# Separate layer-norm sum buffers for the two norms of a layer, with the statistics and the reciprocal-deviation step issued later in the dense schedule of phase B

A Trainium2 kernel in raw Bass for eight cores, reviewed for correctness before it was run.

## The reference

~~~python
import jax, jax.numpy as jnp
from jax import lax
import numpy as np
D_MODEL = 1024
BATCH = 8
SEQ = 8192
DEPTH = 2
HEAD_DIM = 64
SWA_Q_HEADS = 8
SWA_KV_HEADS = 2
SWA_WINDOW = 128
FOX_HEADS = 8
BLOCK = 128
D_FF = 2816
CONV_WIDTH = 3
LN_EPS = 1e-5
NEG_INF = -1e30
FOX_GATE_BIAS_INIT = 3.0
DEEPNORM_ALPHA = (2 * DEPTH) ** 0.25
DEEPNORM_BETA = (8 * DEPTH) ** -0.25
SWA_Q = SWA_Q_HEADS * HEAD_DIM
SWA_KV = SWA_KV_HEADS * HEAD_DIM
FOX_W = FOX_HEADS * HEAD_DIM
SPLIT_SIZES = (SWA_Q, SWA_KV, SWA_KV, FOX_W, FOX_W, FOX_W, FOX_HEADS, D_MODEL, D_MODEL)
N_IN = SWA_Q + 2 * SWA_KV + 3 * FOX_W + FOX_HEADS + 2 * D_MODEL
kernel_name = "hybrid_swa_sink_fox_gated_convffn_deepnorm"
def layer_norm(x, g, b):
    xf = x.astype(jnp.float32)
    mu = jnp.mean(xf, axis=-1, keepdims=True)
    var = jnp.mean(jnp.square(xf - mu), axis=-1, keepdims=True)
    y = (xf - mu) * lax.rsqrt(var + LN_EPS) * g.astype(jnp.float32) + b.astype(jnp.float32)
    return y.astype(x.dtype)
def alibi_slopes(n_heads):
    return jnp.asarray(2.0 ** (-8.0 * np.arange(1, n_heads + 1) / n_heads), dtype=jnp.float32)
def swa_sink_attention(q, k, v, sinks):
    B, S, Hq, d = q.shape
    Hkv = k.shape[2]
    G = Hq // Hkv
    nb = S // BLOCK
    qb = q.reshape(B, nb, BLOCK, Hkv, G, d)
    kb = k.reshape(B, nb, BLOCK, Hkv, d)
    vb = v.reshape(B, nb, BLOCK, Hkv, d)
    def with_prev(t):
        prev = jnp.pad(t, ((0, 0), (1, 0), (0, 0), (0, 0), (0, 0)))[:, :-1]
        return jnp.concatenate([prev, t], axis=2)
    kw, vw = with_prev(kb), with_prev(vb)
    scores = jnp.einsum('bnqhgd,bnkhd->bnhgqk', qb, kw).astype(jnp.float32) * (d ** -0.5)
    q_pos = jnp.arange(BLOCK)[:, None] + BLOCK
    k_pos = jnp.arange(2 * BLOCK)[None, :]
    dist = q_pos - k_pos
    valid = (dist >= 0) & (dist < SWA_WINDOW)
    blk = jnp.arange(nb)[:, None, None]
    valid = valid[None] & ((k_pos[None] >= BLOCK) | (blk > 0))
    slopes = alibi_slopes(Hq).reshape(Hkv, G)
    alibi = -slopes[:, :, None, None] * dist.astype(jnp.float32)[None, None]
    scores = scores + alibi[None, None]
    scores = jnp.where(valid[None, :, None, None], scores, NEG_INF)
    sink = jnp.broadcast_to(sinks.astype(jnp.float32).reshape(Hkv, G)[None, None, :, :, None, None],
                            scores.shape[:-1] + (1,))
    probs = jax.nn.softmax(jnp.concatenate([scores, sink], axis=-1), axis=-1)[..., :-1]
    out = jnp.einsum('bnhgqk,bnkhd->bnqhgd', probs.astype(v.dtype), vw)
    return out.reshape(B, S, Hq * d)
def forgetting_attention(q, k, v, log_f):
    B, S, H, d = q.shape
    nb = S // BLOCK
    c = jnp.cumsum(log_f, axis=1)
    c_k = jnp.transpose(c, (0, 2, 1))
    qb = jnp.transpose(q.reshape(B, nb, BLOCK, H, d), (1, 0, 2, 3, 4))
    cq = jnp.transpose(c.reshape(B, nb, BLOCK, H), (1, 0, 3, 2))
    k_pos = jnp.arange(S)
    scale = d ** -0.5
    def one_block(args):
        q_blk, c_blk, i = args
        s = jnp.einsum('bqhd,bkhd->bhqk', q_blk, k).astype(jnp.float32) * scale
        s = s + c_blk[..., None] - c_k[:, :, None, :]
        q_pos = i * BLOCK + jnp.arange(BLOCK)
        mask = k_pos[None, :] <= q_pos[:, None]
        s = jnp.where(mask[None, None], s, NEG_INF)
        p = jax.nn.softmax(s, axis=-1)
        return jnp.einsum('bhqk,bkhd->bqhd', p.astype(v.dtype), v)
    out = lax.map(one_block, (qb, cq, jnp.arange(nb)))
    return jnp.transpose(out, (1, 0, 2, 3, 4)).reshape(B, S, H * d)
def token_mixer(h, w_in, b_in, sinks, w_proj_a, w_proj_b, w_out):
    B, S, _ = h.shape
    z = h @ w_in + b_in
    idx = [int(i) for i in np.cumsum(SPLIT_SIZES)[:-1]]
    q_a, k_a, v_a, q_b, k_b, v_b, f_logit, g_a, g_b = jnp.split(z, idx, axis=-1)
    y_a = swa_sink_attention(q_a.reshape(B, S, SWA_Q_HEADS, HEAD_DIM),
                             k_a.reshape(B, S, SWA_KV_HEADS, HEAD_DIM),
                             v_a.reshape(B, S, SWA_KV_HEADS, HEAD_DIM), sinks) @ w_proj_a
    log_f = jax.nn.log_sigmoid(f_logit.astype(jnp.float32))
    y_b = forgetting_attention(q_b.reshape(B, S, FOX_HEADS, HEAD_DIM),
                               k_b.reshape(B, S, FOX_HEADS, HEAD_DIM),
                               v_b.reshape(B, S, FOX_HEADS, HEAD_DIM), log_f) @ w_proj_b
    merged = jax.nn.sigmoid(g_a) * y_a + jax.nn.sigmoid(g_b) * y_b
    return merged @ w_out
def conv_gated_ffn(h, w_ffn_in, conv_w, conv_b, w_ffn_out):
    S = h.shape[1]
    gate, up = jnp.split(h @ w_ffn_in, 2, axis=-1)
    gp = jnp.pad(gate, ((0, 0), (CONV_WIDTH - 1, 0), (0, 0)))
    conv = conv_b
    for j in range(CONV_WIDTH):
        conv = conv + conv_w[j] * gp[:, j:j + S]
    return (jax.nn.silu(conv) * up) @ w_ffn_out
def setup_inputs(seed: int = 0) -> dict:
    key = jax.random.key(seed)
    ks = jax.random.split(key, 16)
    f32 = jnp.float32
    L = DEPTH
    beta = DEEPNORM_BETA
    x = jax.random.normal(ks[0], (BATCH, SEQ, D_MODEL), f32)
    ln_mix_g = 1.0 + 0.02 * jax.random.normal(ks[1], (L, D_MODEL), f32)
    ln_mix_b = 0.02 * jax.random.normal(ks[2], (L, D_MODEL), f32)
    col_scale = np.ones((N_IN,), np.float32)
    va0 = SWA_Q + SWA_KV
    col_scale[va0:va0 + SWA_KV] = beta
    vb0 = SWA_Q + 2 * SWA_KV + 2 * FOX_W
    col_scale[vb0:vb0 + FOX_W] = beta
    w_in = jax.random.normal(ks[3], (L, D_MODEL, N_IN), f32) * (D_MODEL ** -0.5) * jnp.asarray(col_scale)
    bias_off = np.zeros((N_IN,), np.float32)
    f0 = SWA_Q + 2 * SWA_KV + 3 * FOX_W
    bias_off[f0:f0 + FOX_HEADS] = FOX_GATE_BIAS_INIT
    b_in = 0.02 * jax.random.normal(ks[4], (L, N_IN), f32) + jnp.asarray(bias_off)
    attn_sinks = 0.5 * jax.random.normal(ks[5], (L, SWA_Q_HEADS), f32)
    w_proj_a = jax.random.normal(ks[6], (L, SWA_Q, D_MODEL), f32) * (SWA_Q ** -0.5) * beta
    w_proj_b = jax.random.normal(ks[7], (L, FOX_W, D_MODEL), f32) * (FOX_W ** -0.5) * beta
    w_out = jax.random.normal(ks[8], (L, D_MODEL, D_MODEL), f32) * (D_MODEL ** -0.5) * beta
    ln_ffn_g = 1.0 + 0.02 * jax.random.normal(ks[9], (L, D_MODEL), f32)
    ln_ffn_b = 0.02 * jax.random.normal(ks[10], (L, D_MODEL), f32)
    w_ffn_in = jax.random.normal(ks[11], (L, D_MODEL, 2 * D_FF), f32) * (D_MODEL ** -0.5) * beta
    conv_w = jax.random.normal(ks[12], (L, CONV_WIDTH, D_FF), f32) * (CONV_WIDTH ** -0.5)
    conv_b = 0.02 * jax.random.normal(ks[13], (L, D_FF), f32)
    w_ffn_out = jax.random.normal(ks[14], (L, D_FF, D_MODEL), f32) * (D_FF ** -0.5) * beta
    return {"x": x, "ln_mix_g": ln_mix_g, "ln_mix_b": ln_mix_b, "w_in": w_in, "b_in": b_in,
            "attn_sinks": attn_sinks, "w_proj_a": w_proj_a, "w_proj_b": w_proj_b, "w_out": w_out,
            "ln_ffn_g": ln_ffn_g, "ln_ffn_b": ln_ffn_b, "w_ffn_in": w_ffn_in, "conv_w": conv_w,
            "conv_b": conv_b, "w_ffn_out": w_ffn_out}
def reference(x, ln_mix_g, ln_mix_b, w_in, b_in, attn_sinks, w_proj_a, w_proj_b, w_out,
              ln_ffn_g, ln_ffn_b, w_ffn_in, conv_w, conv_b, w_ffn_out):
    h = x
    for l in range(DEPTH):
        mix = token_mixer(h, w_in[l], b_in[l], attn_sinks[l], w_proj_a[l], w_proj_b[l], w_out[l])
        h = layer_norm(DEEPNORM_ALPHA * h + mix, ln_mix_g[l], ln_mix_b[l])
        ffn = conv_gated_ffn(h, w_ffn_in[l], conv_w[l], conv_b[l], w_ffn_out[l])
        h = layer_norm(DEEPNORM_ALPHA * h + ffn, ln_ffn_g[l], ln_ffn_b[l])
    return h
~~~

## The kernel before

This version passed the check below.

Parts that the change does not touch are left out, as marked.

~~~python
from collections import deque
from contextlib import ExitStack
import numpy as np
import concourse.bass as bass
import concourse.mybir as mybir
from concourse.bass_utils import run_bass_kernel_spmd
F32 = mybir.dt.float32
BF16 = mybir.dt.bfloat16
AF = mybir.ActivationFunctionType
ALU = mybir.AluOpType
D = 1024
S = 8192
DEPTH = 2
TT = 512
KC = 8
DFF = 2816
FC = DFF // 128
ALPHA = float((2 * DEPTH) ** 0.25)
EPS = 1e-5
CT = 2
WUNIT = 1024
NWU = 13
O_QA, O_KA, O_VA, O_QB, O_KB, O_VB, O_F, O_GA, O_GB = 0, 512, 640, 768, 1280, 1792, 2304, 2312, 3336
class SemObj:
    def __init__(self, nc, name):
        self.cm = nc.semaphore(name)
# ... lines 27 to 62 left out
def build_program():
    NT = S // TT
    NB = S // 128
    nc = bass.Bass("TRN2", target_bir_lowering=False)
    def din(name, shape, dt=F32):
        return nc.dram_tensor(name, list(shape), dt, kind="ExternalInput").ap()
    def dscr(name, shape, dt):
        return nc.dram_tensor(name, list(shape), dt, kind="Internal").ap()
# ... lines 71 to 88 left out
    outT = nc.dram_tensor("outT", [NT, 128, KC, TT], F32, kind="ExternalOutput").ap()
    HB = [dscr(f"HB{l}", [NT, 128, KC, TT], BF16) for l in range(DEPTH)]
# ... lines 91 to 93 left out
    WPOST = dscr("WPOST", [DEPTH, KC, 128, 24 * 128], BF16)
    WO = dscr("WO", [DEPTH, KC, 128, 8 * 128], BF16)
    WF = dscr("WF", [DEPTH, 2 * FC, 128, 8 * 128], BF16)
    WFO = dscr("WFO", [DEPTH, KC, 128, FC * 128], BF16)
    QBP = dscr("QBP", [NT, 128, 4, TT], BF16)
    KBP = dscr("KBP", [8, 128, NT, 256], BF16)
    VBP = dscr("VBP", [8, 128, NB, 128], BF16)
    VRP = dscr("VRP", [8, 128, NB, 128], BF16)
    KP = dscr("KP", [8, 3, S], BF16)
    QP = dscr("QP", [8, 3, S], BF16)
    ED = dscr("ED", [8, S], F32)
    OAT = dscr("OAT", [NT, 128, 4, TT], BF16)
    PE = Eng(nc, nc.tensor, "pe")
    ACT = Eng(nc, nc.scalar, "act")
    DVE = Eng(nc, nc.vector, "dve")
    POOL = Eng(nc, nc.gpsimd, "pool")
    SP = Eng(nc, nc.sync, "sp")
    ENGS = [PE, ACT, DVE, POOL, SP]
# ... lines 112 to 123 left out
    T_ = lambda name, shape, dt: top.enter_context(nc.sbuf_tensor(name, shape, dt))
# ... lines 125 to 131 left out
    CC = T_("CC", [128, NB, 8], F32)
    CR = T_("CR", [128, NT + 1, 8], F32)
# ... lines 134 to 144 left out
    WORDER = [4, 13, 0, 1, 2, 3, 5, 6, 7, 8, 9, 10, 11, 12]
# ... lines 146 to 195 left out
    def phase_a(l, second):
        with ExitStack() as es:
            A = lambda name, shape, dt: es.enter_context(nc.sbuf_tensor(uniq(name), shape, dt))
# ... lines 199 to 231 left out
            banks = Ring([es.enter_context(nc.psum_tensor(uniq(f"pa{i}"), [128, 512], F32)) for i in range(2)])
            sps = es.enter_context(nc.psum_tensor(uniq("pas"), [128, 2, 1024], F32))
            ssl = Ring([sps[:, 0, :], sps[:, 1, :]])
            o0 = es.enter_context(nc.psum_tensor(uniq("pao0"), [128, 512], F32))
            o1 = es.enter_context(nc.psum_tensor(uniq("pao1"), [128, 512], F32))
# ... lines 237 to 307 left out
            def stage_e(parts):
# ... lines 309 to 315 left out
                return out
            def stage_pv(n, parts, t_v):
                PE.wait(t_v, o_free[0], o_free[1])
                for ii, (pi, px, t_p, vt, kb) in enumerate(parts):
                    PE.wait(t_p)
# ... lines 321 to 325 left out
            def stage_n1(t_o):
# ... lines 327 to 339 left out
                ri, rt, rfree = recr.get()
                ACT.wait(t_l, rfree)
                t_r = ACT.sig(act(out=rt[:], in_=lt[:], func=AF.Exp, scale=-1.0))
                lnr.free[li] = t_r
                return ui, us, ri, rt, [t_c, t_r]
            def stage_n2(n, ui, us, ri, rt, t_r, oai, oat, oafree):
                b = n % 4
                qs = slice(b * 128, (b + 1) * 128)
                DVE.wait(t_r, oafree)
                t_n = DVE.sig(nc.vector.tensor_tensor(out=oat[:, :, qs], in0=us[:].rearrange("p (h q) -> p h q", h=4),
                                                      in1=rt[:].rearrange("p (h q) -> p h q", h=4), op=ALU.mult))
# ... lines 351 to 360 left out
            for T in range(NT):
# ... lines 362 to 424 left out
                zflat = zt[:].rearrange("p b h -> p (b h)")
                DVE.wait(t_v, c_prev[0])
                t_zm = DVE.sig(nc.vector.tensor_scalar(out=zm[:], in0=zflat, scalar1=0.0, scalar2=None, op0=ALU.min))
                DVE.wait(t_zm)
# ... lines 429 to 438 left out
                for b in range(4):
                    n = 4 * T + b
                    adds = stage_s(n, (kt, vt), kprv, qt, t_q)
                    for c2 in range(2):
# ... lines 443 to 509 left out
                        if b == 1 and c2 == 1:
# ... lines 511 to 518 left out
                            t_1 = DVE.sig(nc.vector.tensor_copy(out=kp[:, 0, :], in_=dtt[:]))
                            DVE.wait(t_1)
                            t_2 = DVE.sig(nc.vector.tensor_tensor(out=r1[:], in0=dtt[:], in1=kp[:, 0, :], op=ALU.subtract))
                            DVE.wait(t_2)
                            t_3 = DVE.sig(nc.vector.tensor_copy(out=kp[:, 1, :], in_=r1[:]))
                            DVE.wait(t_3)
# ... lines 525 to 542 left out
                    pend_pv = (n, parts_n, t_v, oai, oat, oafree)
                if l == 0 and T >= 1:
                    POOL.wait(t_mm)
                    for _ in range(per):
# ... lines 547 to 556 left out
            t_o = stage_pv(pn, parts, tv)
            while l == 0 and jobs:
                jobs.popleft()()
            SP.wait(t_mm, first_st, stores[("oa", 0)])
# ... lines 561 to 563 left out
    def phase_b(l):
# ... lines 565 to 588 left out
        def wfetch():
            while wnext[0] < len(wseq):
# ... lines 591 to 596 left out
                for u in range(a, a + units):
                    SP.wait(wfree[u])
                    wbusy[u] = True
                SP.wait(cast_tok[(key, l)])
                view = wring[:, a * WUNIT:a * WUNIT + cols]
# ... lines 602 to 617 left out
        for T in range(NT):
            for h in range(8):
                for t in range(0, T, CT):
                    chunks.append((h, t, min(CT, T - t), True))
                chunks.append((h, T, 1, False))
        ch_tok = {}
        ch_free = [None] * 4
# ... lines 625 to 684 left out
                load_pp(i)
            load_q(2)
            load_chunk(2)
            load_chunk(3)
        hb_tok = [None]
        hb_free = [None]
        oa_tok = [None]
        oa_free = [None]
        def load_hb(T):
            if T >= NT:
                return
            SP.wait(hb_free[0], oa_free[0])
            hb_tok[0] = SP.dma(hb[:], HB[l][T], so("pbhb"))
            oa_tok[0] = SP.dma(oab[:], OAT[T], so("pboa"))
        fox_start()
        load_hb(0)
        yield
        with ExitStack() as es:
            A = lambda name, shape, dt: es.enter_context(nc.sbuf_tensor(uniq(name), shape, dt))
            hbuf = [A(f"h{i}", [128, KC, TT], F32) for i in range(2)]
            ob = [A(f"ob{i}", [128, 4, TT], BF16) for i in range(2)]
            actb = A("actb", [128, FC, TT], BF16)
            gbr = Ring([A(f"gb{i}", [128, TT + 2], F32) for i in range(2)])
            tr = Ring([A(f"t{i}", [128, TT], F32) for i in range(3)])
            thr = Ring([A(f"th{i}", [128, TT], F32) for i in range(2)])
            sqr = Ring([A(f"sq{i}", [128, TT], F32) for i in range(2)])
            tmr = Ring([A(f"tm{i}", [128, TT], F32) for i in range(2)])
            acc_r = A("accr", [128, TT], F32)
            acc_q = A("accq", [128, TT], F32)
            mean_s = A("mean", [128, TT], F32)
            var_s = A("vars", [128, TT], F32)
            rstd_l = [A(f"rstd{i}", [128, TT], F32) for i in range(2)]
            nmr_l = [A(f"nmr{i}", [128, TT], F32) for i in range(2)]
            hst = Ring([A(f"hst{i}", [128, TT], BF16) for i in range(2)])
            halo = [A(f"halo{i}", [128, FC, 2], F32) for i in range(2)]
            bg = A("bg", [128, 16], F32)
            lnp = A("lnp", [128, 4, KC], F32)
            cwt = A("cwt", [128, 3, FC], F32)
            cbt = A("cbt", [128, FC], F32)
            pr = Ring([A(f"fp{i}", [128, 2, 2, TT], BF16) for i in range(2)])
            er = [A(f"fe{i}", [128, TT], F32) for i in range(2)]
            ua = [A(f"fu{i}", [128, TT], F32) for i in range(2)]
            rec = A("frec", [128, TT], F32)
            nu = A("fnu", [128, TT], F32)
            btr = [A(f"fbt{i}", [128, NT, 8], F32) for i in range(2)]
            sps = es.enter_context(nc.psum_tensor(uniq("fS"), [128, 2, 2, 512], F32))
            oX = [es.enter_context(nc.psum_tensor(uniq(f"fO{i}"), [128, 512], F32)) for i in range(2)]
            banks = Ring([es.enter_context(nc.psum_tensor(uniq(f"pb{i}"), [128, 512], F32)) for i in range(2)])
            so_b = so("pbb")
            SP.dma(bg[:], b_g[l], so_b)
            SP.dma(lnp[:], ln_in[l], so_b)
            SP.dma(cwt[:], cw_in[l], so_b)
            t_b = SP.dma(cbt[:], cb_in[l], so_b)
            nc.vector.memset(halo[0][:], 0.0)
            t_i = DVE.sig(nc.vector.memset(halo[1][:], 0.0))
            jobs = cast_jobs(l + 1) if l + 1 < DEPTH else deque()
            per = -(-len(jobs) // max(1, NT - 1))
            def bias(T):
                if T == 0 or T >= NT:
                    return
# ... lines 745 to 747 left out
            def fox_tile(T):
                bias(T + 1)
                bt = btr[T % 2]
                if T > 0:
# ... lines 752 to 761 left out
                def emit_s(ui):
# ... lines 763 to 773 left out
                    for u in range(2):
                        PE.wait(s_free[u])
                        for g in range(2):
                            ps = slice(64 * g, 64 * g + 64)
                            ins = mm(sps[:, u, g, cs[u][g]:TT], lhsT=kc[ps, tt, u, :], rhs=q[ps, cs[u][g]:TT], start=True, stop=off)
                        if off:
                            t_s[u] = PE.sig(ins)
                    if not off:
                        PE.wait(pp_tok[i])
                        ka, qa = kaug[i % 2], qaug[i % 2]
                        for u in range(2):
                            for g in range(2):
                                ps = slice(32 * g, 32 * g + 6)
                                c0 = cs[u][g]
                                mm(sps[:, u, g, c0:TT], lhsT=ka[ps, c0:c0 + 128], rhs=qa[ps, c0:TT], start=False, stop=False)
                        for u in range(2):
                            for g in range(2):
                                c0 = cs[u][g]
                                ins = mm(sps[:, u, g, c0:c0 + 128], lhsT=identb[:], rhs=negmb[:], start=False, stop=True)
                            t_s[u] = PE.sig(ins)
                        pp_free[i % 2] = t_s[1]
# ... lines 795 to 797 left out
                    for u in range(2):
                        ACT.wait(t_s[u], pfree)
                        if off:
                            t_p.append(ACT.sig(act(out=pb[:, u], in_=sps[:, u], func=AF.Exp, scale=0.125, bias=bt[:, t, h:h + 1])))
                        else:
                            for g in range(2):
                                c0 = cs[u][g]
                                ins = act(out=pb[:, u, g, c0:TT], in_=sps[:, u, g, c0:TT], func=AF.Exp, scale=0.125)
                            t_p.append(ACT.sig(ins))
                        s_free[u] = t_p[u]
                    if h == 7 and t == T - 1:
                        bt_free[T % 2] = t_p[1]
                    s_out[ui] = (pi, pb, t_p, cs)
                def emit_pv(ui):
# ... lines 812 to 823 left out
                    for u in range(2):
                        PE.wait(t_p[u])
                        for g in range(2):
                            c0 = cs[u][g]
                            ins = mm(o[:, c0:TT], lhsT=vc[:, tt, u + 2 * g, :], rhs=pb[:, u, g, c0:TT],
                                     start=(t == 0 or not off) and u == 0 and g == 0, stop=fin and u == 1 and g == 1)
                    t_o = PE.sig(ins)
                    pr.free[pi] = t_o
# ... lines 832 to 834 left out
                    x = h % 2
                    if off and fin:
                        DVE.wait(t_o, u_free[x], e_tok[i])
                        o_free[ot] = DVE.sig(nc.vector.tensor_tensor(out=ua[x][:], in0=o[:], in1=er[x][:], op=ALU.mult))
# ... lines 839 to 841 left out
                    if not off:
# ... lines 843 to 850 left out
                        else:
                            nc.vector.tensor_tensor(out=nu[xs, :], in0=o[0:64, :], in1=ua[x][0:64, :], op=ALU.add)
                            t_u = DVE.sig(nc.vector.tensor_tensor(out=rec[xs, :], in0=o[64:128, :], in1=ua[x][64:128, :], op=ALU.add))
                            u_free[x] = t_u
                        o_free[ot] = t_u
                        if x == 1:
                            norm(T, h // 2, t_u)
                def norm(T, p, t_u):
# ... lines 859 to 868 left out
                    for q in range(4):
                        bgq.append(lambda q=q: recip(q))
                    bgq.append(fin_)
                if T == 1:
                    load_e(8)
                    load_e(9)
                n = len(units)
                for ui in range(n + 1):
                    cost = 0.0
                    if ui < n:
                        emit_s(ui)
                        cost += 2.0 if units[ui][1] < T else 4.5
                    if ui >= 1:
                        emit_pv(ui - 1)
                        cost += 4.0 if units[ui - 1][1] < T else 2.5
                    for _ in range(2):
                        if bgq:
                            bgq.popleft()()
                    yield cost
                while bgq:
                    bgq.popleft()()
                    yield 0.0
            def fox_cost(T):
                return 8 * (T * 6.0 + 7.0)
            ln1q, ln2q = deque(), deque()
            h_tok = [None, None]
            h_free = [None, None]
            mg_tok = [None]
            mg_free = [None]
            hb1_tok = [None, None]
            hb1_free = [None]
            act_tok = [None]
            act_free = [None]
            halo_tok = [None, None]
            acc = {"ar": None, "aq": None, "pe": None}
            rs = [{"t": None, "dve": None, "pool": None} for _ in range(2)]
            stores = {}
            hb_st = [[None, None]]
            def tick():
                if ln2q:
                    ln2q.popleft()()
                elif ln1q:
                    ln1q.popleft()()
            def load_h(T):
                if T >= NT:
                    return
                SP.wait(h_free[T % 2])
                h_tok[T % 2] = SP.dma(hbuf[T % 2][:], hres[T], so(f"pbh{T % 2}"))
            def stats_chunk(h, m, t_r, T):
                qi, sq, qfree = sqr.get()
                if NT // 2 - 1 <= T < NT - 2:
                    POOL.wait(t_r, qfree)
                    t_q = POOL.sig(nc.gpsimd.tensor_tensor(out=sq[:], in0=h[:, m, :], in1=h[:, m, :], op=ALU.mult))
                else:
                    ACT.wait(t_r, qfree)
                    t_q = ACT.sig(act(out=sq[:], in_=h[:, m, :], func=AF.Square))
                if m == 0:
                    DVE.wait(t_r, acc["pe"])
                    acc["ar"] = DVE.sig(nc.vector.tensor_copy(out=acc_r[:], in_=h[:, 0, :]))
                    POOL.wait(t_q, acc["pe"])
                    acc["aq"] = POOL.sig(nc.gpsimd.tensor_copy(out=acc_q[:], in_=sq[:]))
                else:
                    DVE.wait(t_r, acc["ar"])
                    acc["ar"] = DVE.sig(nc.vector.tensor_tensor(out=acc_r[:], in0=acc_r[:], in1=h[:, m, :], op=ALU.add))
                    POOL.wait(t_q, acc["aq"])
                    acc["aq"] = POOL.sig(nc.gpsimd.tensor_tensor(out=acc_q[:], in0=acc_q[:], in1=sq[:], op=ALU.add))
                sqr.free[qi] = acc["aq"]
            def ln_stats(q, i):
                rstd_s, nmr_s = rstd_l[i], nmr_l[i]
                b1, k1, f1 = banks.get()
                PE.wait(acc["ar"], f1)
                t_1 = PE.sig(mm(k1[:], lhsT=onesf[:], rhs=acc_r[:], start=True, stop=True))
                b2, k2, f2 = banks.get()
                PE.wait(acc["aq"], f2)
                t_2 = PE.sig(mm(k2[:], lhsT=onesf[:], rhs=acc_q[:], start=True, stop=True))
                acc["pe"] = t_2
                DVE.wait(t_1)
                t_m = DVE.sig(nc.vector.tensor_scalar(out=mean_s[:], in0=k1[:], scalar1=1.0 / D, scalar2=None, op0=ALU.mult))
                banks.free[b1] = t_m
                DVE.wait(t_m)
                t_v = DVE.sig(nc.vector.tensor_tensor(out=var_s[:], in0=mean_s[:], in1=mean_s[:], op=ALU.mult))
                DVE.wait(t_v, t_2)
                t_v = DVE.sig(nc.vector.scalar_tensor_tensor(out=var_s[:], in0=k2[:], scalar=1.0 / D, in1=var_s[:], op0=ALU.mult, op1=ALU.subtract))
                banks.free[b2] = t_v
                ACT.wait(t_v)
                t_l = ACT.sig(act(out=var_s[:], in_=var_s[:], func=AF.Ln, bias=eps_t[:, 0:1], scale=1.0))
                ACT.wait(t_l, rs[i]["dve"])
                t_r = ACT.sig(act(out=rstd_s[:], in_=var_s[:], func=AF.Exp, scale=-0.5))
                def nmr():
                    DVE.wait(t_r, rs[i]["pool"])
                    rs[i]["t"] = DVE.sig(nc.vector.scalar_tensor_tensor(out=nmr_s[:], in0=mean_s[:], scalar=-1.0, in1=rstd_s[:], op0=ALU.mult, op1=ALU.mult))
                    POOL.wait(rs[i]["t"])
                q.append(nmr)
            def ln_pre(h, m, pst, i):
                ti, tb, tfree = tmr.get()
                DVE.wait(rs[i]["t"], tfree)
                t_a = DVE.sig(nc.vector.tensor_tensor(out=tb[:], in0=h[:, m, :], in1=rstd_l[i][:], op=ALU.mult))
                rs[i]["dve"] = t_a
                POOL.wait(t_a)
                t_t = POOL.sig(nc.gpsimd.tensor_tensor(out=tb[:], in0=tb[:], in1=nmr_l[i][:], op=ALU.add))
                rs[i]["pool"] = t_t
                pst[m] = (ti, tb, t_t)
            def ln_post(h, m, pst, gi, T):
                ti, tb, t_t = pst[m]
                if T < NT // 2:
                    ACT.wait(t_t)
                    t_o = ACT.sig(act(out=h[:, m, :], in_=tb[:], func=AF.Identity, scale=lnp[:, gi, m:m + 1], bias=lnp[:, gi + 1, m:m + 1]))
                    tmr.free[ti] = t_o
                    return t_o
                DVE.wait(t_t)
                t_o = DVE.sig(nc.vector.tensor_scalar(out=h[:, m, :], in0=tb[:], scalar1=lnp[:, gi, m:m + 1], scalar2=lnp[:, gi + 1, m:m + 1],
                                                      op0=ALU.mult, op1=ALU.add))
                tmr.free[ti] = t_o
                return t_o
            def queue_ln1(h, T):
                pst = {}
                def step(m):
                    if m < KC:
                        ln_pre(h, m, pst, 0)
                    if m > 0:
                        t_o = ln_post(h, m - 1, pst, 0, T)
                        if T < NT - 1:
                            POOL.wait(t_o, hb1_free[0])
                            hb1_tok[0] = POOL.sig(nc.gpsimd.tensor_copy(out=hb1[:, m - 1, :], in_=h[:, m - 1, :]))
                        else:
                            POOL.wait(t_o, hb_free[0])
                            hb1_tok[1] = POOL.sig(nc.gpsimd.tensor_copy(out=hb[:, m - 1, :], in_=h[:, m - 1, :]))
                for m in range(KC + 1):
                    ln1q.append(lambda m=m: step(m))
            def queue_ln2(h, T):
                pst = {}
                def step(m):
                    if m < KC:
                        ln_pre(h, m, pst, 1)
                    if m > 0:
# ... lines 1004 to 1007 left out
                        if l < DEPTH - 1:
                            hi, hs, hfree = hst.get()
                            POOL.wait(t_o, hfree)
                            t_h = POOL.sig(nc.gpsimd.tensor_copy(out=hs[:], in_=h[:, m - 1, :]))
                            SP.wait(t_h)
                            hst.free[hi] = SP.dma(HB[l + 1][T, :, m - 1, :], hs[:], so(f"pbhs{hi}"))
                            stores[("hs", hi)] = hst.free[hi]
                            if T == 0:
                                hb_st[0][hi] = hst.free[hi]
                            fr.append(t_h)
                        h_free[T % 2] = fr
                        if m == KC:
                            load_h(T + 2)
                for m in range(KC + 1):
                    ln2q.append(lambda m=m: step(m))
            def group(view, rows, rhs, n, bank, lo, hi):
                for k in range(lo, hi):
                    ins = mm(bank[:], lhsT=view[:, rows + k, :], rhs=rhs[:, k, :], start=(k == 0), stop=(k == n - 1))
                return ins
            def gp(T):
                O = ob[T % 2]
                for m in range(KC):
# ... lines 1030 to 1032 left out
                    for x in range(2):
# ... lines 1034 to 1039 left out
                        ACT.wait(t_g, hfree)
                        t_th = ACT.sig(act(out=th[:], in_=bank[:], func=AF.Tanh, bias=bg[:, 8 * x + m:8 * x + m + 1], scale=0.5))
                        banks.free[bi] = t_th
                        tick()
                        yield 4.0
                        bi, bank, bfree = banks.get()
                        src = oab if x == 0 else O
                        if x == 1 and m == 0:
                            PE.wait(ob_tok[T])
                        PE.wait(bfree)
                        t_y = PE.sig(group(view, 16 + 4 * x, src, 4, bank, 0, 4))
                        ti, tb, tfree = tr.get()
                        DVE.wait(t_y, t_th, tfree)
                        t_m = DVE.sig(nc.vector.scalar_tensor_tensor(out=tb[:], in0=th[:], scalar=1.0, in1=bank[:], op0=ALU.add, op1=ALU.mult))
                        banks.free[bi] = t_m
                        thr.free[hi] = t_m
                        pair.append((ti, tb))
                        tick()
                        yield 4.0
                    wdone(span, t_y)
                    POOL.wait(t_m, mg_free[0])
                    mg_tok[0] = POOL.sig(nc.gpsimd.tensor_tensor(out=mg[:, m, :], in0=pair[0][1][:], in1=pair[1][1][:], op=ALU.add))
                    tr.free[pair[0][0]] = tr.free[pair[1][0]] = mg_tok[0]
                    if m == 1 or m == 5:
                        for _ in range(per // 2 + 1):
                            if jobs:
                                jobs.popleft()()
                hb_free[0] = t_y
                oa_free[0] = t_y
                ob_free[T % 2] = t_y
                load_hb(T + 1)
            def wo_stage(T):
                h = hbuf[T % 2]
                for m in range(KC):
                    view, wtok, span = wget()
                    bi, bank, bfree = banks.get()
                    PE.wait(wtok, bfree, mg_tok[0])
                    group(view, 0, mg, 8, bank, 0, 4)
                    yield 4.0
                    t_mm = PE.sig(group(view, 0, mg, 8, bank, 4, 8))
                    wdone(span, t_mm)
                    DVE.wait(t_mm, h_tok[T % 2])
                    t_r = DVE.sig(nc.vector.scalar_tensor_tensor(out=h[:, m, :], in0=h[:, m, :], scalar=2.0 * ALPHA, in1=bank[:], op0=ALU.mult, op1=ALU.add))
                    banks.free[bi] = t_r
                    if m == 0 and 0 < T < NT - 1:
                        ln_stats(ln2q, 1)
                        queue_ln2(hbuf[(T - 1) % 2], T - 1)
                    stats_chunk(h, m, t_r, T)
                    yield 4.0
                mg_free[0] = t_mm
            def dense_iter(T):
                h = hbuf[T % 2]
                if T < NT - 1:
                    yield from wo_stage(T)
                    if T > 0:
                        ln2q.popleft()()
                    g = gp(T + 1)
                    for _ in range(2):
                        yield next(g)
                    ln_stats(ln1q, 0)
                    queue_ln1(h, T)
                    yield from g
                    while ln1q or ln2q:
                        tick()
                    if T == NT - 2:
                        yield from wo_stage(T + 1)
                last = T >= NT - 2
                hx = hb1 if T < NT - 1 else hb
                psum_taps = NT // 2 - 1 <= T < NT - 2
                POOL.wait(halo_tok[1])
                hin, hout = halo[T % 2], halo[(T + 1) % 2]
                PE.wait(hb1_tok[0] if T < NT - 1 else hb1_tok[1])
                fs = {}
                t_act = [None] * FC
                def gate_psum(f, bi, bank, t_g):
                    ti, tb, tfree = tr.get()
                    DVE.wait(t_g, tfree)
                    t_1 = DVE.sig(nc.vector.tensor_scalar(out=tb[:], in0=bank[:], scalar1=cwt[:, 2, f:f + 1], scalar2=cbt[:, f:f + 1], op0=ALU.mult, op1=ALU.add))
                    DVE.wait(t_1)
                    t_2 = DVE.sig(nc.vector.scalar_tensor_tensor(out=tb[:, 1:TT], in0=bank[:, 0:TT - 1], scalar=cwt[:, 1, f:f + 1], in1=tb[:, 1:TT],
                                                                 op0=ALU.mult, op1=ALU.add))
                    DVE.wait(t_2, halo_tok[0])
                    t_3 = DVE.sig(nc.vector.scalar_tensor_tensor(out=tb[:, 2:TT], in0=bank[:, 0:TT - 2], scalar=cwt[:, 0, f:f + 1], in1=tb[:, 2:TT],
                                                                 op0=ALU.mult, op1=ALU.add))
                    t_4 = DVE.sig(nc.vector.scalar_tensor_tensor(out=tb[:, 0:1], in0=hin[:, f, 1:2], scalar=cwt[:, 1, f:f + 1], in1=tb[:, 0:1], op0=ALU.mult, op1=ALU.add))
                    t_5 = DVE.sig(nc.vector.tensor_copy(out=hout[:, f, :], in_=bank[:, TT - 2:TT]))
                    banks.free[bi] = t_5
                    DVE.wait(t_4)
                    t_6 = DVE.sig(nc.vector.scalar_tensor_tensor(out=tb[:, 0:2], in0=hin[:, f, :], scalar=cwt[:, 0, f:f + 1], in1=tb[:, 0:2], op0=ALU.mult, op1=ALU.add))
                    halo_tok[1] = t_6
                    fs[f] = dict(ti=ti, tb=tb, conv=t_6)
                def gate_out(f, bi, bank, t_g):
# ... lines 1132 to 1135 left out
                    ACT.wait(t_g, gfree)
                    t_ge = ACT.sig(act(out=gb[:, 2:TT + 2], in_=bank[:], func=AF.Identity))
                    banks.free[bi] = t_ge
                    POOL.wait(gfree)
                    t_hl = POOL.sig(nc.gpsimd.tensor_copy(out=gb[:, 0:2], in_=hin[:, f, :]))
                    ti, tb, tfree = tr.get()
                    POOL.wait(t_ge, tfree)
                    t_1 = POOL.sig(nc.gpsimd.tensor_scalar(out=tb[:], in0=gb[:, 2:TT + 2], scalar1=cwt[:, 2, f:f + 1], scalar2=cbt[:, f:f + 1],
                                                           op0=ALU.mult, op1=ALU.add))
                    t_ho = POOL.sig(nc.gpsimd.tensor_copy(out=hout[:, f, :], in_=gb[:, TT:TT + 2]))
                    halo_tok[0] = t_ho
                    fs[f] = dict(gi=gi, gb=gb, ti=ti, tb=tb, tap=[t_ge, t_hl, t_1], ho=t_ho)
                def taps(f):
                    z = fs[f]
# ... lines 1150 to 1152 left out
                    DVE.wait(z["tap"])
                    t_2 = DVE.sig(nc.vector.scalar_tensor_tensor(out=tb[:], in0=gb[:, 1:TT + 1], scalar=cwt[:, 1, f:f + 1], in1=tb[:], op0=ALU.mult, op1=ALU.add))
                    DVE.wait(t_2)
                    z["conv"] = DVE.sig(nc.vector.scalar_tensor_tensor(out=tb[:], in0=gb[:, 0:TT], scalar=cwt[:, 0, f:f + 1], in1=tb[:], op0=ALU.mult, op1=ALU.add))
                    gbr.free[z["gi"]] = [z["conv"], z["ho"]]
                def tanh_(f):
# ... lines 1159 to 1161 left out
                    z["hi"], z["th"] = hi, th
                    z["tanh"] = ACT.sig(act(out=th[:], in_=z["tb"][:], func=AF.Tanh, scale=0.5))
                def silu_(f):
                    z = fs[f]
                    DVE.wait(z["tanh"])
                    z["silu"] = DVE.sig(nc.vector.scalar_tensor_tensor(out=z["tb"][:], in0=z["th"][:], scalar=1.0, in1=z["tb"][:], op0=ALU.add, op1=ALU.mult))
                    thr.free[z["hi"]] = z["silu"]
                def fin_(f):
# ... lines 1170 to 1174 left out
                for i in range(FC + 3):
                    if last and i == 1:
                        if T == NT - 2:
                            ln_stats(ln1q, 0)
                            queue_ln1(hbuf[(T + 1) % 2], T + 1)
                        else:
                            ln_stats(ln2q, 1)
                            queue_ln2(hbuf[(T - 1) % 2], T - 1)
                    if last and i % 2 == 0:
                        tick()
                    if i < FC:
                        view, wtok, span = wget()
# ... lines 1187 to 1204 left out
                        group(view, 0, hx, 8, z["banku"], 0, 4)
                        silu_(i - 2)
                        yield 4.0
                        z["t_u"] = t_u = PE.sig(group(view, 0, hx, 8, z["banku"], 4, 8))
                        wdone(span, t_u)
                    if 1 <= i <= FC:
                        tanh_(i - 1)
                    if 2 <= i < FC + 2:
                        yield 4.0
                while last and (ln1q or ln2q):
                    tick()
                hb1_free[0] = t_u
                for m in range(KC):
                    view, wtok, span = wget()
                    bi, bank, bfree = banks.get()
                    PE.wait(wtok, bfree)
                    for lo in range(0, FC, 4):
                        hi = min(FC, lo + 4)
                        PE.wait(t_act[hi - 1])
                        ins = group(view, 0, actb, FC, bank, lo, hi)
                        if lo + 4 < FC:
                            yield 4.0
                    t_mm = PE.sig(ins)
                    wdone(span, t_mm)
                    DVE.wait(t_mm)
                    t_r = DVE.sig(nc.vector.scalar_tensor_tensor(out=h[:, m, :], in0=h[:, m, :], scalar=2.0 * ALPHA, in1=bank[:], op0=ALU.mult, op1=ALU.add))
                    banks.free[bi] = t_r
                    stats_chunk(h, m, t_r, T)
                    yield 2.0
                act_free[0] = t_mm
                if T == NT - 1:
                    ln_stats(ln2q, 1)
                    queue_ln2(h, T)
            def merge(ga, ca, gb_, cb):
                a = b = 0.0
                la = lb = True
                while la or lb:
                    if la and (not lb or a * cb <= b * ca):
                        v = next(ga, None)
                        if v is None:
                            la = False
                        else:
                            a += v
                    elif lb:
                        v = next(gb_, None)
                        if v is None:
                            lb = False
                        else:
                            b += v
            for i, _ in enumerate(fox_tile(0)):
                if i == 1:
                    wfetch()
            DVE.wait(t_b)
            t_bg = DVE.sig(nc.vector.tensor_scalar(out=bg[:], in0=bg[:], scalar1=0.5, scalar2=None, op0=ALU.mult))
            ACT.wait(t_b, t_bg)
# ... lines 1260 to 1272 left out
            if l + 1 < DEPTH:
                SP.wait(act_free[0], cast_tok[("w1", l + 1)], hb_st[0])
                for c in WORDER:
# ... lines 1276 to 1279 left out
                    if c == 4:
                        ld_tok[0] = SP.dma(reg_h[0][:], HB[l + 1][0], so("pald0"))
            while ln2q:
                tick()
            barrier(list(stores.values()))
    for l in range(DEPTH):
# ... lines 1286 to 1306 left out
def host_layout(inputs):
    f = lambda a: np.ascontiguousarray(np.asarray(a, dtype=np.float32))
    w_in, b_in = f(inputs["w_in"]), f(inputs["b_in"])
    L = w_in.shape[0]
# ... lines 1311 to 1334 left out
def kernel(**inputs):
# ... lines 1336 to 1341 left out
    for b in range(x.shape[0]):
        m = dict(common)
        m["xf"] = np.ascontiguousarray(x[b].reshape(-1, TT, KC, 128).transpose(0, 3, 2, 1))
        in_maps.append(m)
    res = run_bass_kernel_spmd(nc, in_maps, core_ids=list(range(8)))
    out = np.stack([np.ascontiguousarray(res.results[b]["outT"].transpose(0, 3, 2, 1).reshape(-1, D)) for b in range(x.shape[0])], axis=0)
    return out.astype(np.float32)
~~~

## The change

Each of the two layer norms gets its own pair of running-sum tiles and its own tokens, so the sums for the mixer norm of tile T can start while the feed-forward norm of tile T-1 has not yet been reduced. That lets `ln_stats` move to later points (m == 2 in `wo_stage`, six steps into `gp`), where the vector and GpSimd sums have had time to finish and the tensor engine does not stall on them. The Ln and Exp that form the reciprocal deviation become a queued step of their own, so the scalar engine is not blocked on the variance at the point of issue. The arithmetic is meant to stay the same.

~~~diff
--- before.py
+++ after.py
@@ -708,10 +708,10 @@
             tr = Ring([A(f"t{i}", [128, TT], F32) for i in range(3)])
             thr = Ring([A(f"th{i}", [128, TT], F32) for i in range(2)])
             sqr = Ring([A(f"sq{i}", [128, TT], F32) for i in range(2)])
             tmr = Ring([A(f"tm{i}", [128, TT], F32) for i in range(2)])
-            acc_r = A("accr", [128, TT], F32)
-            acc_q = A("accq", [128, TT], F32)
+            acc_r = [A(f"accr{i}", [128, TT], F32) for i in range(2)]
+            acc_q = [A(f"accq{i}", [128, TT], F32) for i in range(2)]
             mean_s = A("mean", [128, TT], F32)
             var_s = A("vars", [128, TT], F32)
             rstd_l = [A(f"rstd{i}", [128, TT], F32) for i in range(2)]
             nmr_l = [A(f"nmr{i}", [128, TT], F32) for i in range(2)]
@@ -899,9 +899,9 @@
             hb1_free = [None]
             act_tok = [None]
             act_free = [None]
             halo_tok = [None, None]
-            acc = {"ar": None, "aq": None, "pe": None}
+            sums = [{"ar": None, "aq": None, "pe": None} for _ in range(2)]
             rs = [{"t": None, "dve": None, "pool": None} for _ in range(2)]
             stores = {}
             hb_st = [[None, None]]
             def tick():
@@ -913,9 +913,10 @@
                 if T >= NT:
                     return
                 SP.wait(h_free[T % 2])
                 h_tok[T % 2] = SP.dma(hbuf[T % 2][:], hres[T], so(f"pbh{T % 2}"))
-            def stats_chunk(h, m, t_r, T):
+            def stats_chunk(h, m, t_r, T, i):
+                acc, ar, aq = sums[i], acc_r[i], acc_q[i]
                 qi, sq, qfree = sqr.get()
                 if NT // 2 - 1 <= T < NT - 2:
                     POOL.wait(t_r, qfree)
                     t_q = POOL.sig(nc.gpsimd.tensor_tensor(out=sq[:], in0=h[:, m, :], in1=h[:, m, :], op=ALU.mult))
@@ -923,25 +924,27 @@
                     ACT.wait(t_r, qfree)
                     t_q = ACT.sig(act(out=sq[:], in_=h[:, m, :], func=AF.Square))
                 if m == 0:
                     DVE.wait(t_r, acc["pe"])
-                    acc["ar"] = DVE.sig(nc.vector.tensor_copy(out=acc_r[:], in_=h[:, 0, :]))
+                    acc["ar"] = DVE.sig(nc.vector.tensor_copy(out=ar[:], in_=h[:, 0, :]))
                     POOL.wait(t_q, acc["pe"])
-                    acc["aq"] = POOL.sig(nc.gpsimd.tensor_copy(out=acc_q[:], in_=sq[:]))
+                    acc["aq"] = POOL.sig(nc.gpsimd.tensor_copy(out=aq[:], in_=sq[:]))
                 else:
                     DVE.wait(t_r, acc["ar"])
-                    acc["ar"] = DVE.sig(nc.vector.tensor_tensor(out=acc_r[:], in0=acc_r[:], in1=h[:, m, :], op=ALU.add))
+                    acc["ar"] = DVE.sig(nc.vector.tensor_tensor(out=ar[:], in0=ar[:], in1=h[:, m, :], op=ALU.add))
                     POOL.wait(t_q, acc["aq"])
-                    acc["aq"] = POOL.sig(nc.gpsimd.tensor_tensor(out=acc_q[:], in0=acc_q[:], in1=sq[:], op=ALU.add))
+                    acc["aq"] = POOL.sig(nc.gpsimd.tensor_tensor(out=aq[:], in0=aq[:], in1=sq[:], op=ALU.add))
                 sqr.free[qi] = acc["aq"]
             def ln_stats(q, i):
                 rstd_s, nmr_s = rstd_l[i], nmr_l[i]
+                acc = sums[i]
+                t_r = [None]
                 b1, k1, f1 = banks.get()
                 PE.wait(acc["ar"], f1)
-                t_1 = PE.sig(mm(k1[:], lhsT=onesf[:], rhs=acc_r[:], start=True, stop=True))
+                t_1 = PE.sig(mm(k1[:], lhsT=onesf[:], rhs=acc_r[i][:], start=True, stop=True))
                 b2, k2, f2 = banks.get()
                 PE.wait(acc["aq"], f2)
-                t_2 = PE.sig(mm(k2[:], lhsT=onesf[:], rhs=acc_q[:], start=True, stop=True))
+                t_2 = PE.sig(mm(k2[:], lhsT=onesf[:], rhs=acc_q[i][:], start=True, stop=True))
                 acc["pe"] = t_2
                 DVE.wait(t_1)
                 t_m = DVE.sig(nc.vector.tensor_scalar(out=mean_s[:], in0=k1[:], scalar1=1.0 / D, scalar2=None, op0=ALU.mult))
                 banks.free[b1] = t_m
@@ -949,16 +952,18 @@
                 t_v = DVE.sig(nc.vector.tensor_tensor(out=var_s[:], in0=mean_s[:], in1=mean_s[:], op=ALU.mult))
                 DVE.wait(t_v, t_2)
                 t_v = DVE.sig(nc.vector.scalar_tensor_tensor(out=var_s[:], in0=k2[:], scalar=1.0 / D, in1=var_s[:], op0=ALU.mult, op1=ALU.subtract))
                 banks.free[b2] = t_v
-                ACT.wait(t_v)
-                t_l = ACT.sig(act(out=var_s[:], in_=var_s[:], func=AF.Ln, bias=eps_t[:, 0:1], scale=1.0))
-                ACT.wait(t_l, rs[i]["dve"])
-                t_r = ACT.sig(act(out=rstd_s[:], in_=var_s[:], func=AF.Exp, scale=-0.5))
+                def rstd():
+                    ACT.wait(t_v)
+                    t_l = ACT.sig(act(out=var_s[:], in_=var_s[:], func=AF.Ln, bias=eps_t[:, 0:1], scale=1.0))
+                    ACT.wait(t_l, rs[i]["dve"])
+                    t_r[0] = ACT.sig(act(out=rstd_s[:], in_=var_s[:], func=AF.Exp, scale=-0.5))
                 def nmr():
-                    DVE.wait(t_r, rs[i]["pool"])
+                    DVE.wait(t_r[0], rs[i]["pool"])
                     rs[i]["t"] = DVE.sig(nc.vector.scalar_tensor_tensor(out=nmr_s[:], in0=mean_s[:], scalar=-1.0, in1=rstd_s[:], op0=ALU.mult, op1=ALU.mult))
                     POOL.wait(rs[i]["t"])
+                q.append(rstd)
                 q.append(nmr)
             def ln_pre(h, m, pst, i):
                 ti, tb, tfree = tmr.get()
                 DVE.wait(rs[i]["t"], tfree)
@@ -1080,12 +1085,15 @@
                     wdone(span, t_mm)
                     DVE.wait(t_mm, h_tok[T % 2])
                     t_r = DVE.sig(nc.vector.scalar_tensor_tensor(out=h[:, m, :], in0=h[:, m, :], scalar=2.0 * ALPHA, in1=bank[:], op0=ALU.mult, op1=ALU.add))
                     banks.free[bi] = t_r
-                    if m == 0 and 0 < T < NT - 1:
-                        ln_stats(ln2q, 1)
-                        queue_ln2(hbuf[(T - 1) % 2], T - 1)
-                    stats_chunk(h, m, t_r, T)
+                    if 0 < T < NT - 1:
+                        if m == 2:
+                            ln_stats(ln2q, 1)
+                            queue_ln2(hbuf[(T - 1) % 2], T - 1)
+                        if m == 5:
+                            tick()
+                    stats_chunk(h, m, t_r, T, 0)
                     yield 4.0
                 mg_free[0] = t_mm
             def dense_iter(T):
                 h = hbuf[T % 2]
@@ -1093,9 +1101,9 @@
                     yield from wo_stage(T)
                     if T > 0:
                         ln2q.popleft()()
                     g = gp(T + 1)
-                    for _ in range(2):
+                    for _ in range(6):
                         yield next(g)
                     ln_stats(ln1q, 0)
                     queue_ln1(h, T)
                     yield from g
@@ -1228,9 +1236,9 @@
                     wdone(span, t_mm)
                     DVE.wait(t_mm)
                     t_r = DVE.sig(nc.vector.scalar_tensor_tensor(out=h[:, m, :], in0=h[:, m, :], scalar=2.0 * ALPHA, in1=bank[:], op0=ALU.mult, op1=ALU.add))
                     banks.free[bi] = t_r
-                    stats_chunk(h, m, t_r, T)
+                    stats_chunk(h, m, t_r, T, 1)
                     yield 2.0
                 act_free[0] = t_mm
                 if T == NT - 1:
                     ln_stats(ln2q, 1)
~~~

## The check

The check is the build for the chip, then a run in the instruction-level simulator with its race detector on. The run must end, and the outputs must be finite and agree with the reference within bounds. The ways it can end:

A. it passes
B. a data race: two accesses to the same memory (SBUF, PSUM or DRAM) that nothing orders, a PSUM bank conflict among them
C. a semaphore race: a wait that different increments can meet, or an increment or clear that is not ordered with a wait and can change what the wait sees
D. deadlock or hang: instructions wait on each other for ever, whether the build finds the cycle, the simulator stops, or the run times out
E. NaN or inf turns up in an output or on the way
F. wrong values: finite, but they differ from the reference by more than the check allows
G. a read of memory that was never written or still holds another tile's data, or an access out of bounds
H. the build refuses the kernel: no space, an operand or instruction that the hardware rules do not allow, or a check of the builder such as low-precision accumulation
I. the chip stops the program with an error

## The review, before the run

**Shared `mean_s` and `var_s` (least trust).** The sums are doubled, but these two tiles still serve both norms, and both their readers are now deferred. Every earlier `rstd` and `nmr` must therefore be issued before the next `ln_stats`.
- For 0 < T < NT-1, the queues are empty on entry, because the previous iteration ran `while ln1q or ln2q: tick()` and its feed-forward part added nothing.
- At m == 2, `ln2q` becomes [rstd, nmr, step0..step8]. The `tick()` at m == 5 takes `rstd`, and `ln2q.popleft()()` after `wo_stage` takes `nmr`. Only then does `ln_stats(ln1q, 0)` run.
- `nmr` makes the vector engine wait on `t_r[0]`, the Exp that last reads `var_s`. The next vector write of `var_s` follows it in program order. `mean_s` is written and read only by the vector engine.
- The mixer norm's `rstd` and `nmr` sit behind the remaining LN2 steps, which do not read `mean_s` or `var_s`. The drain loop runs before the next `ln_stats`.

**Edges of T.**
- T = 0 queues no LN2 and skips the pop.
- `wo_stage(NT-1)` fails the test `0 < T < NT - 1`, so it neither reduces nor ticks.
- In the last two feed-forward loops, eleven items are queued at i == 1. The ticks at i = 2, 4, ..., 24 number twelve, and `while last and (ln1q or ln2q)` follows in any case.
- The final LN2 is drained by `while ln2q`.

**`acc_r` and `acc_q`.** Index 0 is written only by `wo_stage` and reduced by `ln_stats(ln1q, 0)`. Index 1 is written only by the output projection and reduced by `ln_stats(ln2q, 1)`. The two chunks of `wo_stage(T)` that now precede the LN2 reduction touch index 0 only. Reuse waits on `acc["pe"]`, the second matmul's token, which covers the first in PE order. Between `wo_stage(NT-2)` and `wo_stage(NT-1)`, index 0 has been reduced.

**`rstd_l` and `nmr_l`.** `rstd` reads `rs[i]["dve"]` when it is called, after all earlier steps of that norm. That token is later than the previous `nmr`, so both readers of the old value are covered. `nmr` still waits on `rs[i]["pool"]`. Steps come after `nmr` in the same queue, so `rs[i]["t"]` is current.

**Closures.** `t_v` is the final variance token when `rstd` runs. `t_r` is a per-call list, filled before `nmr` reads it. `acc` is local in both functions, and both visible callers of `stats_chunk` pass the new index.

**PSUM banks.** The ring has two banks and `ln_stats` takes two. At m == 2 the chunk's bank already carries `t_r`. In `gp`, the sixth yield must not fall inside an open group. The part of the gate group left out may contain one extra yield. With three yields per x, the sixth ends m = 0; with two, it ends x = 0 of m = 1. In both cases `banks.free[bi] = t_m` is set.

**Queue length in `gp`.** There are 32 visible ticks. The first six yields consume four to six, and the remaining LN2 steps plus eleven LN1 items fit easily.

**`tmr` (two slots).** A step holds one slot across calls. LN2 has priority and drains before LN1 starts, and no LN2 is queued while LN1 is under way.

**Hang.** Every wait takes a token from an instruction already issued, so issue order is a valid completion order. The number of signals is unchanged.

**Numerics and initialisation.** The operations, dtypes and scales are the same. Each sum is started by a copy at m == 0, so nothing unwritten is read.

**Space.** The two extra tiles add 4 KiB per partition. Phase B's visible scoped tiles come to about 124 KiB before the change and 128 KiB after. The weight ring is 26 KiB, and the activation, chunk and constant tiles left out add perhaps 50 KiB. The Trainium skill's SBUF page gives about 208 KiB usable. This probably fits, but not by a wide margin, and the hidden allocations keep it from being closed fully.

Chances: A 83%, B 4%, C 1%, D 2%, E 1%, F 2%, G 1%, H 5%, I 1%.

Forecast: A

## The result

The version passed the check. It also gave the right result on a Trainium2 chip.

## Which parts matter

Each of these was run through the same check:

- the change without its part at lines 712 to 713 (from `acc_r = A("accr", [128, TT], F32)`) of the kernel before: was refused by the build ("AssertionError: tensor_copy partition size mismatch: AP[0] has 512 partitions, AP[1] has 128 partitions /   line 1257, in merge: v = next(gb_, None) /   line 1101, in dense_iter: yield from wo_stage(T)")

## Why

The riskiest place is the pair `mean_s` and `var_s`. The change doubles the sums but leaves these two tiles shared by both norms, and it moves the Ln and Exp into a queued `rstd`. Each `rstd` and `nmr` must therefore be issued before the next `ln_stats`.

For a tile with `0 < T < NT - 1`, both queues are empty on entry, because the previous tile ran `while ln1q or ln2q:` before its feed-forward part, and that part queued nothing. At `m == 2` the LN2 queue becomes `rstd`, `nmr` and nine steps. The `tick()` at `m == 5` issues `rstd`, and `ln2q.popleft()()` after `wo_stage` issues `nmr`. If the lines left out of `gp` add at most one yield per `x`, its first six yields contain at least four ticks, so some LN2 steps also precede `ln_stats(ln1q, 0)`.

That issue order places three waits.
- `DVE.wait(t_r[0], rs[i]["pool"])` in `nmr` holds the vector engine until the Exp that reads `var_s` has ended. The next write of `var_s` is later on that engine.
- `DVE.wait(rs[i]["t"], tfree)` in `ln_pre` waits for `nmr`, the last reader of `mean_s`, before `mean_s` is written again.
- `ACT.wait(t_l, rs[i]["dve"])` runs when `rstd` is called. All steps of the previous norm with that index have been issued by then, so the token it waits for is that of the last read of the old `rstd_l[i]`.

Had `ln_stats(ln1q, 0)` come while the LN2 `rstd` was still queued, the vector engine could have written a new variance over the one that Ln was to read, and no wait in `rstd` would have kept that write after the read. Dropping only the tick at `m == 5` is milder. The pop would take `rstd`, and the first tick of `gp` would take `nmr`, still in time. Neither was run.

The second place is the sums. `wo_stage` now adds two chunks of tile T before LN2 of tile T-1 is reduced. Index 0 is written only by `stats_chunk(h, m, t_r, T, 0)` and reduced only by `ln_stats(ln1q, 0)`. Index 1 has the output projection as its writer and `ln_stats(ln2q, 1)` as its reader. No reduction of an index falls between its own eight chunks, so the branch for `m > 0` is safe without a wait on `acc["pe"]`. The copy at `m == 0` does wait on it. That token belongs to the second matmul, and matmuls complete in program order (the Trainium skill, page "TensorE: Matmul & The Clock Gate").

One shared pair would fail twice with the new schedule. The copy at `m == 0` would erase the LN2 sums before they were reduced. After the reduction at `m == 2`, the GpSimd add into the square sum waits on `t_q` and `acc["aq"]`, not on the matmul that reads the sum. This was not run.

The one run with a part left out does not show this. Without the lists, `acc_r[i]` indexes a single tile instead of choosing one of two, and the build stops with "AP[0] has 512 partitions, AP[1] has 128 partitions". It proves that the indexing needs the lists, and says nothing about a hazard.

The last tiles hold as well. `wo_stage(NT - 1)` skips the new branch, so it neither reduces nor ticks. In the feed-forward loop eleven items meet the twelve ticks at i = 2 to 24, and `while last and (ln1q or ln2q):` takes any rest.

For PSUM, the bank of the chunk at `m == 2` already has `banks.free[bi] = t_r` when `ln_stats` asks for two banks. The exact point of the sixth yield in `gp` depends on lines left out. The passed check closes that, and it closes the space for the 4 KiB per partition as well. Whether the change saves time is not shown.

## On a chip

This version also gave the right result on a Trainium2 chip, so the simulator's pass is confirmed for that run. The chip run by itself does not prove that the vector engine's reuse of `mean_s` and `var_s` is safe under every timing; that rests on the waits. The Trainium skill's page "VectorE: DVE Perf Modes" says program order does not make a same-engine read after a write safe, and the code answers with explicit waits such as `DVE.wait(t_m)`.

## The review in hindsight

The forecast was right. The deciding step was to name `mean_s` and `var_s` as still shared and to count the queue: "The `tick()` at m == 5 takes `rstd`, and `ln2q.popleft()()` after `wo_stage` takes `nmr`. Only then does `ln_stats(ln1q, 0)` run." The second was to give each sum index one writer and one reducer and to see that the two early chunks "touch index 0 only".

One argument is thinner than the code allows. For `mean_s` the review says only that it is "written and read only by the vector engine", which rests on program order. The code has more: `ln_pre` waits on `rs[i]["t"]`, the token of `nmr`, before the next `ln_stats` writes `mean_s`.

The review also did not work out that the `m > 0` branch has no wait on `acc["pe"]`, and so is safe only while no reduction of that index falls between its chunks. The remaining doubt over space could not be closed from the visible lines; the build closed it.

## What to carry to other kernels

When a change doubles some buffers and defers work, list the tiles that stay shared and show that every deferred reader is issued before the next writer, by counting queue items against ticks and pops, and that a wait orders the writer after the reader. Check which branch of an accumulator waits for its reader: a wait only at the first chunk is enough only if no reduction falls inside the sequence. When one part of a change is taken out and the build refuses it over a shape, that shows the parts fit together, not that the part prevents a race.
